# Encoder layers: attention, depthwise convolution module, chunk MLP and feed-forward blocks

A Trainium2 kernel in Tile, and a series of changes to it. Each change is traced through the code, then its result is given.

The kernel keeps the activations as eight tiles `x` of [P, NT], with channels on the partitions, and runs its projections on float32r high and low parts of weights and inputs. In `conv_module`, each of eight channel tiles is gated into a `_glu` tile, and its 31 depthwise taps are split between TensorE, which multiplies shifted copies by diagonal blocks, and VectorE with ScalarE, which accumulate the rest in `_cv`. `join` adds both parts, `squares` forms column sums and sums of squares by matmuls with `ones`, and a layer norm with Silu follows. The string `CORDER`, under `tc.manual_schedule`, orders the steps on ScalarE, VectorE, GpSimd and TensorE. Semaphores and buffer slots come from the framework, which gives a tile its slot at the first write and frees it after the last access.

## The inputs

The reference program's inputs, by name, type and shape:

~~~text
x_prompt: float32 [1, 512, 1024]
x_sample: float32 [1, 64, 1024]
cache_attn_k: float32 [2, 1, 128, 4, 64]
cache_attn_v: float32 [2, 1, 128, 4, 64]
state_conv: float32 [1, 1, 30, 1024]
state_ffn_conv: float32 [4, 1, 2, 5632]
rel_bias_table: float32 [32, 16]
norm_gain: float32 [4, 4, 1024]
attn_w_qkv: float32 [2, 1024, 1536]
attn_b_qkv: float32 [2, 1536]
attn_w_o: float32 [2, 1024, 1024]
attn_b_o: float32 [2, 1024]
attn_sinks: float32 [2, 16]
conv_w_pw1: float32 [1, 1024, 2048]
conv_b_pw1: float32 [1, 2048]
conv_w_dw: float32 [1, 31, 1024]
conv_b_dw: float32 [1, 1024]
conv_ln_g: float32 [1, 1024]
conv_ln_b: float32 [1, 1024]
conv_w_pw2: float32 [1, 1024, 1024]
conv_b_pw2: float32 [1, 1024]
cmlp_w_in: float32 [1, 1024, 4096]
cmlp_b_in: float32 [1, 4096]
cmlp_ln_g: float32 [1, 2048]
cmlp_ln_b: float32 [1, 2048]
cmlp_w_s: float32 [1, 4, 128, 128]
cmlp_b_s: float32 [1, 4, 128]
cmlp_w_out: float32 [1, 2048, 1024]
cmlp_b_out: float32 [1, 1024]
ffn_w_up: float32 [4, 1024, 5632]
ffn_w_dw: float32 [4, 3, 5632]
ffn_b_dw: float32 [4, 5632]
ffn_w_down: float32 [4, 2816, 1024]
~~~

## The kernel

This version passes the check below. Parts that the changes do not touch are left out, as marked.

~~~python
from contextlib import ExitStack
import concourse.bass as bass
import concourse.tile as tile
from concourse import mybir
from concourse.masks import make_identity
from concourse._compat import with_exitstack
F32 = mybir.dt.float32
F32R = mybir.dt.float32r
I32 = mybir.dt.int32
AF = mybir.ActivationFunctionType
ALU = mybir.AluOpType
AX = mybir.AxisListType
PSUM = bass.MemoryType.PSUM
DRAM = bass.MemoryType.DRAM
P = 128
D = 1024
KD = 8
NT = 576
HALF = ((0, 256), (256, 320))
FF = 2816
NF = 22
NEG = -1.0e30
APART = 1
CPACKS = (5, 4, 4, 4, 4, 4, 3, 3)
CORDER = (
    "R0 H2 R08 y0 R1 y1 R2 t1 H2 t0 i1 h2 g1 y2 r1 i0 l2 b1 C1 l2 g0 h2 d1 r0 d1 b0 x2 v0 l2 v1 l2 d0 x2 d03 C0 d0 x2 d04 "
    "x2 d0 t2 d1 i2 g2 d1 e1 H3 t2 e1 d1 i2 g2 e1 d1 b2 H3 d1 e0 d1 h3 d1 e0 d12 e0 d1 h3 e0 d12 e0 l32 e1 C2 j0 l3 x3 j1 "
    "l3 d2 x3 d24 x3 t3 H4 d2 i3 d22 x3 d2 H4 d22 h4 d2 e2 l42 e2 d2 H5 h4 d2 e2 l42 e2 g3 H5 y5 t3 r2 h5 x4 j2 v2 l5 i3 l5 "
    "g3 H6 h5 x4 y3 y7 b3 l52 C3 r3 t4 x4 v3 d3 i4 g4 d33 x4 h6 d34 x5 H6 t4 d3 i4 g4 x5 d3 b4 C4 d32 h6 d3 e3 t5 d3 e3 i5 "
    "g5 y4 e3 l62 e3 l62 r4 H7 j3 x5 v4 d43 H7 d4 m0 d4 h7 d4 l72 d4 W0 x5 n1 d42 u0 x6 h7 l7 z1 l7 z3 t5 W1 q1 d4 q3 z0 i5 "
    "d4 q0 z2 g5 x6 d4 b5 C5 d4 d5 r5 t6 q2 v5 d5 i6 x6 g6 d54 x6 O0 d54 e4 O1 t6 e4 d5 i6 g6 e5 d52 e5 d5 o0 e5 o0 o1 W2 "
    "e5 o1 d4 w5 b6 y6 d6 e4 W3 j5 e4 d6 z5 d6 w4 d6 C6 d6 x7 j4 d6 z4 d6 x7 d63 x7 d6 t7 d6 i7 g7 d6 x7 O2 d64 e6 O3 t7 d6 "
    "i7 e6 g7 o2 b7 e6 o2 d7 q4 C7 d7 w6 d7 r7 d7 r6 d7 q5 v6 j6 v7 d7 z6 d7 q6 d76 e7 d72 e7 d7 e7 d72 w7 o32 j7 z7 q7 K0"
)
AORDER = (
    "h00 l002 x00 h01 x00 t00 l01 i00 l01 B00 B01 x01 t00 h02 i00 l022 x01 t01 i01 h03 l03 S00 l03 S00 x02 m002 t01 h10 "
    "m002 n00 i01 l10 S01 e00 S01 l10 x02 e00 m01 e00 m01 e00 t02 m01 f00 i02 m01 h11 n01 r00 a00 S02 g00 a00 e01 t02 S02 "
    "g00 x03 e01 m022 i02 l11 e01 m02 h12 m02 T00 n02 t03 S03 e01 l11 S03 f01 x03 m03 i03 m03 P00 r01 e02 m03 g01 m03 e02 "
    "n03 g01 e02 l12 e03 l12 V00 e03 x10 a012 o002 t03 e03 w00 i03 w00 e03 T01 t10 x10 f03 P01 r03 a03 i10 g03 a03 e02 g03 "
    "f02 h13 r02 a02 g02 a02 T03 l13 g02 T01 P03 t10 S04 P01 T03 l13 S05 i10 V01 m04 m05 P03 m05 T02 o01 m04 o01 S05 n04 "
    "T02 P02 w01 S06 w01 e04 m05 S06 P02 m05 x11 n05 e04 m062 f04 e05 r04 B02 e05 m062 e05 g04 V02 n06 e05 t11 f05 a04 e06 "
    "V03 r05 a05 o02 g05 a05 o02 T04 e06 x11 g05 w022 o032 P04 w03 e06 w03 e06 f06 O00 r06 T05 a06 g06 T04 a06 S07 P05 t11 "
# ... lines 43 to 56 left out
BORDER = {
    "xf": (
        "L0 L1 E0 Q0 D0 E1 w0 L2 c04 Q1 c04 L3 c0 E2 l0 Q2 l0 d0 w1 E3 L4 V0 Q3 X0 l1 H0 S0 l1 G0 E4 L5 N0 Q4 V1 V2 X1 P0 "
        "w2 L6 E5 X2 V3 S1 X3 S2 L7 V4 H1 X4 H2 N1 H3 N2 S3 P0 N3 H4 P1 A0 E6 S4 N4 w3 P0 P1 E7 P0 P1 V5 P0 P1 V6 Q5 P2 V7 "
        "P1 Q6 P2 X5 P3 Q7 P2 X6 P3 H5 G0 X7 S5 N5 S6 P2 l2 P3 S7 P2 H6 P3 l2 A0 H7 l3 P2 F0 P0 P3 l3 a0 P1 I0 N6 B0 N7 j0 "
        "P0 j0 P2 r0 P0 r0 Z0 j05 P3 j0 P2 j0 P3 r02 J0 r05 P3 v0 R0 x0 Z3 q0 v1 s0 v2 P1 h0 x1 Z2 v3 s1 P1 n0 h1 Z1 x2 n1 "
        "U3 h2 U0 e0 s2 U3 x3 U0 U2 n2 s3 U1 v4 h3 U0 x4 U1 n3 U2 s4 v5 U1 h4 U0 v6 U2 n4 g0 v7 x5 U2 x6 U0 s5 U2 x7 h5 U3 "
        "e1 s6 U1 s7 U3 n5 h6 g0 h7 n6 U3 n7 o0 U1 U3 O0 U1 k02 U0 k02 U1 k02 U0 k02 U1 k0 K0 U0 M0 U2 U3 f0 U2 U3 U2 f1"
    ),
    "vf": (
        "L0 D0 E0 Q0 L1 c0 w0 c08 l02 w1 d0 L2 E1 V0 Q1 V1 X0 X1 H0 l1 H1 l1 S0 S1 V2 w2 V3 X2 N0 E2 N1 H2 P0 P1 X3 P0 Q2 "
        "N2 P1 S2 G0 V4 H3 X4 S3 P0 V5 P1 F0 V6 A0 H4 N3 I0 V7 w3 N4 P0 P1 X5 P0 S4 P1 X6 P2 H5 X7 P3 P2 H6 j0 P3 j0 P2 N5 "
        "H7 P3 P2 N6 S5 P3 P0 N7 S6 P3 P0 j0 S7 P3 j02 P1 j0 A0 j03 P3 l2 a0 J0 l2 l3 B0 P3 l3 P2 P0 Z0 r05 Z3 r04 v0 P2 R0 "
        "x0 P2 v1 s0 P1 P2 x1 h0 Z2 v2 q0 x2 h1 P1 Z1 n0 s1 n1 s2 U1 h2 e0 U2 U1 n2 U2 v3 U0 x3 U1 U0 v4 s3 U2 v5 h3 g0 x4 "
        "n3 h4 U0 x5 U3 s4 U1 n4 h5 U0 v6 s5 U1 x6 U0 v7 h6 U2 x7 U3 s6 n5 U2 s7 U3 n6 h7 U1 e1 g0 n7 U1 o0 U2 U1 O0 U0 k02 "
        "U3 k02 U0 k02 U3 k02 U0 k0 K0 U3 M0 U2 U3 f0 U2 U3 f1"
    ),
    "fv": (
        "L0 L1 E0 Q0 D0 E1 w0 L2 c04 Q1 c04 L3 c0 E2 l0 Q2 l0 d0 w1 E3 L4 V0 Q3 X0 l1 S0 H0 l1 L5 N0 E4 V1 P1 w2 X1 G0 E5 "
        "L6 V2 H1 X2 Q4 V3 H2 X3 L7 N1 S1 H3 N2 E6 S2 S3 N3 P1 w3 V4 P0 P1 X4 P0 P1 V5 P0 H4 X5 A0 S4 V6 P3 H5 X6 P2 P0 S5 "
        "N4 P2 P3 H6 N5 P2 P3 Q5 V7 P2 P3 Q6 E7 P1 P3 S6 X7 P1 Q7 P3 N6 P2 H7 P0 l2 G0 S7 N7 P0 l2 F0 A0 l3 P1 a0 I0 l3 P1 "
        "j0 B0 j02 P0 j0 P2 j0 P3 j02 P2 j0 P3 j0 P2 r0 J0 r06 Z3 r02 v0 x0 R0 v1 s0 P0 x1 Z0 q0 v2 h0 Z1 x2 s1 n0 h1 Z2 v3 "
        "h2 n1 s2 U3 e0 U0 U3 U0 x3 U2 e1 U1 s3 U2 h3 U1 n2 g0 n3 U0 v4 U3 x4 U0 v5 U3 s4 x5 U2 h4 U1 v6 s5 U2 n4 h5 U1 x6 "
        "U3 n5 s6 U0 v7 h6 U2 x7 U0 U3 n6 h7 U2 s7 U0 n7 U3 U0 U3 U1 g0 U1 o0 U2 U1 O0 U2 U1"
    ),
    "fm": (
        "L0 L1 E0 Q0 D0 E1 w0 L2 c04 Q1 c04 L3 c0 E2 l0 Q2 l0 d0 w1 E3 L4 V0 Q3 X0 V1 S0 X1 H0 G0 l1 S1 H1 N0 L5 E4 N1 Q4 "
        "l1 P0 w2 L6 E5 V2 X2 Q5 V3 S2 L7 X3 H2 E6 S3 N2 H3 l2 Q6 P0 P1 N3 A0 w3 E7 P1 V4 P0 P1 X4 Q7 P0 P2 V5 S4 P1 G0 V6 "
        "H4 X5 P2 X6 S5 P3 P2 N4 F0 P3 V7 P2 S6 P0 X7 I0 H5 l2 S7 P2 P1 H6 N5 A0 l3 H7 P1 a0 P2 l3 P3 P0 B0 N6 N7 P3 P0 j0 "
# ... lines 86 to 100 left out
FTAIL = 8
MLAG = 2
LTAIL = 3
LNLAG = 2
OUTER = 3
SP1 = 2
EV = 3
OPART = 3
FLAG = 2
POOLW = 2
WCUT = 512
LT = 384
BUCKETS = {
# ... lines 114 to 131 left out
):
    nc = tc.nc
    V, S, G, T = nc.vector, nc.scalar, nc.gpsimd, nc.tensor
    def pool(name, bufs=1, **kw):
        return ctx.enter_context(tc.tile_pool(name=name, bufs=bufs, **kw))
# ... lines 137 to 149 left out
    def mm_tile(name):
        return mmp.tile([P, 512], F32, tag="mm", name=name)
    def ms_tile(name):
        return msp.tile([P, 512], F32, tag="ms", name=name)
    def h_tile(name, dt=F32R):
        return hp.tile([P, NT], dt, tag="h", name=name)
    def b_tile(name, shape, dt=F32):
        return bp.tile(shape, dt, tag="b", name=name)
    def u_tile(name, shape, dt=F32):
        return up.tile(shape, dt, tag="ub", name=name)
    def w_tile(name, shape, dt=F32):
        return wp.tile(shape, dt, tag="t", name=name)
    def dram(ap, off, dims):
        return bass.AP(ap.tensor, ap.offset + off, dims)
    ident = cp.tile([P, P], F32, tag="ident", name="ident")
    make_identity(nc, ident)
    ident4 = cp.tile([P, 32], F32, tag="ident4", name="ident4")
# ... lines 167 to 170 left out
    ones = cp.tile([P, P], F32, tag="ones", name="ones")
    G.memset(ones, 1.0)
    thirty2 = cp.tile([P, 1], F32, tag="thirty2", name="thirty2")
    G.memset(thirty2, 1.0 / 32)
    def columns(name, pieces, n, tile_pool=None, tag="ct", bufs=2):
        pt = ms_tile(f"{name}_ps")
        ct = (tile_pool or sp).tile([P, n], F32, tag=tag, bufs=bufs, name=name)
        at, group, used, stage = 0, [], 0, None
        cuts = []
        for src, rows in pieces:
            done = 0
            while done < rows:
                take = min(rows - done, P - used)
                cuts.append((src, done, take, at, used))
                done += take
                used += take
                if used == P:
                    at, used = at + P, 0
        starts = sorted({c[3] for c in cuts})
        for a in starts:
            stage = w_tile(f"{name}_r{a}", [P, P])
            m = 0
            for src, done, take, at_, used_ in cuts:
                if at_ == a:
                    to = stage[used_ : used_ + take]
                    if len(src.shape) == 3:
                        to = to.rearrange("r (a b) -> r a b", a=src.shape[1])
                    nc.sync.dma_start(to, src[done : done + take])
                    m = max(m, used_ + take)
            T.transpose(pt[:, a : a + m], stage[:m], ident[:m, :m])
        S.copy(ct, pt[:, :n])
        return ct
# ... lines 203 to 205 left out
    def staged(name, load, shape):
# ... lines 207 to 209 left out
        st = stp.tile([P, 1024], F32, tag="st", name=f"{name}_f")
# ... lines 211 to 215 left out
    def weights(name, load, shape, eng=V):
        return split_weights(staged(name, load, shape), eng)
    def split_weights(stage, eng=V):
        name, n, st, view = stage
        hi = whp.tile([P, 1024], F32R, tag="wh", name=f"{name}_h")
        lo = wlp.tile([P, 1024], F32R, tag="wl", name=f"{name}_l")
# ... lines 222 to 232 left out
    def lo_eng(n):
        return V if n >= POOLW else None
    def rows_cols(w, k0, nk, c0, ncol):
        return w[k0 * P : (k0 + nk) * P, c0 : c0 + ncol].rearrange("(k p) c -> p k c", p=P)
    def wload(name, w, k0, nk, c0, ncol, eng=V):
        def load(st):
            nc.sync.dma_start(st, rows_cols(w, k0, nk, c0, ncol))
# ... lines 240 to 247 left out
    def bank(name, m=P, n=512):
        made = []
        def get():
            if not made:
                made.append(mm_tile(name)[:m, :n])
            return made[0]
        return get
    class Product:
        def __init__(self, bank, items, w=0):
            self.bank, self.items, self.w = bank, items, w
        def all(self):
            mm3(self.bank(), self.items)
# ... lines 260 to 266 left out
        def step(self, k):
            mm3(self.bank(), self.items, k, k + 1)
# ... lines 269 to 274 left out
    def rsqrt_steps(name, ps, n, scale, eps):
        def narrow(tag, dt=F32):
            return sp.tile([P, 5], dt, tag=f"rq_{tag}", name=f"{name}_{tag}")[:, :n]
        v, b = narrow("v"), narrow("b", I32)
        y = b.bitcast(F32)
        t, u, z, w, o, s1, s2 = (narrow(tag) for tag in ("t", "u", "z", "w", "o", "s1", "s2"))
        return o, [
            lambda: V.tensor_scalar(v, ps, scale, eps, ALU.mult, ALU.add),
            lambda: V.tensor_scalar(b, v.bitcast(I32), -0.5, 1597463007.0, ALU.mult, ALU.add),
            lambda: V.tensor_tensor(t, y, y, ALU.mult),
            lambda: V.scalar_tensor_tensor(u, t, -0.5 * 0.375, v, ALU.mult, ALU.mult),
            lambda: V.scalar_tensor_tensor(z, u, 1.5 * 0.375, y, ALU.add, ALU.mult),
            lambda: V.tensor_tensor(s1, z, z, ALU.mult),
            lambda: V.scalar_tensor_tensor(s2, s1, 1.0 / 0.375**2, v, ALU.mult, ALU.mult),
            lambda: V.scalar_tensor_tensor(w, s2, 10.0 / 3.0, s2, ALU.subtract, ALU.mult),
            lambda: V.scalar_tensor_tensor(o, w, 5.0, z, ALU.add, ALU.mult),
        ]
# ... lines 292 to 297 left out
        def __init__(self, name, hf, ps=None):
            self.ps, self.hf, self.first = ms_tile(f"{name}_c") if ps is None else ps, hf, True
        def add(self, parts, last, weight=None):
            columns = [(0, P, 0, 0), (0, P, 1, P)] + [(0, 64, 2, 256), (64, 64, 2, 192)] * self.hf
            ops = [(t, c) for t in parts for c in columns]
            for q, (t, (o, m, j, a)) in enumerate(ops):
                T.matmul(self.ps[o : o + m, j : j + 1], t[:, a : a + m], (ones if weight is None else weight)[:, :1], start=self.first, stop=(last and q >= len(ops) - 1 - self.hf))
                self.first = False
# ... lines 306 to 308 left out
    def spread(name, r, hf, ps=None, upper=False):
# ... lines 310 to 315 left out
        return ps[:, : HALF[hf][1]]
    def half(t, hf):
        a, n = HALF[hf]
        return t[:, a : a + n]
    class Squares:
# ... lines 321 to 323 left out
        def add(self, src, eng=None):
            def square(q):
                if eng:
                    eng.tensor_tensor(q, src, src, ALU.mult)
                else:
                    S.activation(q, src, AF.Square)
            if self.n == 0:
                square(self.acc)
            else:
                q = self.new(f"{self.name}_sq{self.n}", [P, 320])[:, : HALF[self.hf][1]]
                square(q)
                if self.n < KD - self.apart:
                    G.tensor_tensor(self.acc, self.acc, q, ALU.add)
                else:
                    self.parts.append(q)
            self.n += 1
        def begin(self):
            self.rows = RowSums(self.name, self.hf)
            self.rows.add(self.parts[:-1], False)
            self.parts = self.parts[-1:]
        def sums(self):
            self.rows = self.rows or RowSums(self.name, self.hf)
            return self.rows.all(self.parts)
        @property
        def ps(self):
            return self.rows.ps
    class BankSums:
        def __init__(self, name, acc, hf, new, tag=ms_tile):
            self.name, self.acc, self.hf, self.new, self.tag = name, half(acc, hf), hf, new, tag
            self.n, self.parts, self.ps = 0, [], None
        def add(self, src):
            q = self.new(f"{self.name}_sq{self.n + len(self.parts)}", [P, 320])[:, : HALF[self.hf][1]]
            S.activation(q, src, AF.Square)
            self.parts.append(q)
        def flush(self):
# ... lines 359 to 364 left out
            self.parts = []
        def copy(self):
            S.copy(self.acc, self.ps[:, : HALF[self.hf][1]])
        def sums(self):
            rows = RowSums(self.name, self.hf, self.ps)
            rows.add([self.acc], True, thirty2)
            return self.ps[:, : 2 + self.hf]
    x = [xp.tile([P, NT], F32, tag=f"x{t}", name=f"x{t}") for t in range(KD)]
    class Norm:
        def __init__(self, i, s):
# ... lines 375 to 379 left out
            self.acc = cp.tile([P, NT], F32, tag="accx", name=f"{n}_acc")
            self.R = cp.tile([P, NT], F32, tag="R", name=f"{n}_R")
            self.r, self.sq = [None, None], [None, None]
        def high(self, t, hf):
            S.activation(half(self.hi[t], hf), half(x[t], hf), AF.Copy, scale=gain(self.i, self.s, t))
        def low(self, t, hf):
            V.scalar_tensor_tensor(half(self.lo[t], hf), half(x[t], hf), gain(self.i, self.s, t), half(self.hi[t], hf).bitcast(F32), ALU.mult, ALU.subtract)
        def square(self, t, hf, eng=None):
            if self.sq[hf] is None:
                if (self.i, self.s) == (layers[0], 0):
                    self.sq[hf] = Squares(f"{self.name}_{hf}", self.acc, hf, 0)
                else:
                    self.sq[hf] = BankSums(f"{self.name}_{hf}", self.acc, hf, w_tile, ms_tile if hf else mm_tile)
            self.sq[hf].add(half(x[t], hf), *(eng,) * (eng is not None))
# ... lines 394 to 397 left out
        def spread(self, hf):
            S.copy(half(self.R, hf), spread(f"{self.name}_{hf}", self.r[hf], hf, self.sq[hf].ps))
# ... lines 400 to 403 left out
        def pair(self, k, hf):
            return half(self.hi[k], hf), half(self.lo[k], hf)
# ... lines 406 to 409 left out
    class Output:
        def __init__(self, i, s, bias=None):
# ... lines 412 to 414 left out
            acc = cp.tile([P, NT], F32, tag="accy", name=f"{self.name}_acc")
# ... lines 416 to 418 left out
        def psum(self, m, hf):
            return mm_tile(f"{self.name}_p{m}_{hf}")[:, : HALF[hf][1]]
        def evacuate(self, m, hf, ps, first, last, square=True):
            ys = half(self.y[m], hf)
            if not first:
# ... lines 424 to 432 left out
        def scale_steps(self, hf):
            self.r[hf], steps = rsqrt_steps(f"{self.name}_{hf}", self.sq[hf].sums(), 2 + hf, 1.0 / D, 1e-6)
            return steps
        def block(self, name, wchunk, per, kt, first, last, tail=4, m0=0):
            for m0 in range(m0, KD, per):
                wh, wl = wchunk(m0)
# ... lines 439 to 457 left out
    CONV_ENGINES = {mybir.EngineType.Activation, mybir.EngineType.DVE, mybir.EngineType.Pool, mybir.EngineType.PE}
# ... lines 459 to 461 left out
    ENGINES = {mybir.EngineType.DVE, mybir.EngineType.PE}
    def between(out, n, begun):
# ... lines 464 to 467 left out
        at = {}
        def part(hf, j):
            made = parts[hf]
            while sum(len(p[0]) for p in made) <= j:
                made.append(next(begun[len(made)]))
            return [q for p in made for q in p[0]][j]
# ... lines 474 to 481 left out
        def do(kind, t):
            hf = int(kind.islower())
            ys, xs = half(out.y[t], hf), half(x[t], hf)
            if kind == "L":
                evacuations[t] = late[t]()
            elif kind == "E":
                evacuations[t](square=False)
            elif kind == "Q":
                out.sq[1].add(half(out.y[out.left[t][0]], 1))
            elif kind == "G":
                out.sq[1].flush()
            elif kind == "F":
                out.sq[1].copy()
            elif kind in "DI":
                chains["cj"["DI".index(kind)]] = out.scale_steps("DI".index(kind))
            elif kind in "BO":
                chains["rk"["BO".index(kind)]] = n.rms_steps("BO".index(kind))
            elif kind in "cjrk":
                chains[kind].pop(0)()
            elif kind in "dJ":
                hf = "dJ".index(kind)
                rb[hf] = spread(f"{out.name}_{hf}", out.r[hf], hf, out.sq[hf].ps)
            elif kind == "w":
                load(t)
            elif kind == "l":
                lows[t].pop(0)()
            elif kind in "Vv":
                V.tensor_tensor(ys, rb[hf], ys, ALU.mult)
            elif kind in "Xx":
                V.scalar_tensor_tensor(xs, ys, gain(out.i, out.s, t), xs, ALU.mult, ALU.add)
            elif kind in "Hh":
                n.high(t, hf)
            elif kind in "Ss":
                n.square(t, hf)
            elif kind in "Nn":
                n.low(t, hf)
            elif kind in "Ag":
                n.sq[hf].flush()
            elif kind in "ao":
                n.sq["ao".index(kind)].copy()
            elif kind in "RK":
                hf = "RK".index(kind)
                rb[n, hf] = spread(f"{n.name}_{hf}", n.r[hf], hf, n.sq[hf].ps)
            elif kind in "qM":
                hf = "qM".index(kind)
                S.copy(half(n.R, hf), rb[n, hf])
            elif kind == "P":
                part(0, t).early(times("P", t))
            elif kind == "Z":
                part(0, t).late()
            elif kind == "U":
                part(1, t).step(times("U", t))
            else:
                parts["ef".index(kind)][t][1]()
# ... lines 536 to 613 left out
    FBLK = ((0, 2), (2, 4), (6, 4), (10, 4), (14, 4), (18, 4))
    def ffn(i):
# ... lines 616 to 619 left out
        fo = sp.tile([P, 2, 2, 44], F32, tag="fo", bufs=1, name=f"f{i}_fo")
# ... lines 621 to 623 left out
        def pair(p):
# ... lines 625 to 630 left out
            def begin():
                for q in range(2):
                    c = q * NF + p
                    ub.append(up.tile([P, 580], F32, tag="ub", name=f"{n}_ub{q}"))
# ... lines 635 to 665 left out
        def block(b):
            k0, nk = FBLK[b]
            last = b == len(FBLK) - 1
            def wchunk(m0):
                return wload(f"f{i}_d{b}_{m0}", w_down, k0, nk, m0 * P, 256)
            def kt(k, hf):
# ... lines 672 to 689 left out
        for s, dst in ((0, p_ffn_conv), (1, s_ffn_conv)):
            pt = ms_tile(f"f{i}_fo{s}")
            T.transpose(pt[:88, :P], fo[:, s].rearrange("p t c -> p (t c)"), ident)
            rows = sp.tile([88, P], F32, tag="forow", bufs=1, name=f"f{i}_fr{s}")
# ... lines 694 to 696 left out
    def relative_bias():
        if rel:
            return rel[0]
        table = cp.tile([32, 16], F32, tag="table", name="table")
# ... lines 701 to 707 left out
        bias_1 = dp.tile([16, LT], F32, tag="bias1", name="bias_1")
        nc.sync.dma_start(bias_1, bsb)
        bias_r = dp.tile([P, 16 * LT], F32, tag="biasr", name="bias_r")
# ... lines 711 to 713 left out
    def attention(i, j, late=False):
# ... lines 715 to 719 left out
        ct = sp.tile([P, 18], F32, tag="ct", name=f"{n}_ct")
        vb = sp.tile([P, 256], F32, tag="mix", name=f"{n}_vb")
        sink = sp.tile([P, 2, 16], F32, tag="sink", name=f"{n}_sink")
        nsink = sp.tile([P, 2, 16], F32, tag="nsink", name=f"{n}_nsink")
# ... lines 724 to 860 left out
        class Unit:
# ... lines 862 to 876 left out
            def narrow(self, tag):
                return sp.tile([P, 4], F32, tag=tag, bufs=3, name=f"{self.name}_{tag}")[:, : self.nh]
# ... lines 879 to 934 left out
            def keep(self):
                k, nh = self.next("P"), self.nh
                pp, kn = self.turned[k]
                pT = up.tile([P, 512], F32, tag="ub", name=f"{self.name}_pt{k}")
                S.copy(pT[:kn, : nh * P], pp[:kn, : nh * P])
                self.pT.append((pT, kn))
            def values(self):
                p, b, w = self.p, self.b, self.nh // 2 * P
                self.po = mm_tile(f"{self.name}_o")
                for k, (pT, kn) in enumerate(self.pT):
# ... lines 945 to 948 left out
                    for s in range(2):
                        hd = (2 * p + s) * 64
                        T.matmul(self.po[64 * s : 64 * s + 64, :w], v[:kn, hd : hd + 64], pT[:kn, s * w : (s + 1) * w], start=(k == 0), stop=(k == self.nkb - 1))
            def columns(self, kind):
                q = self.next(kind)
                w = 64 if self.smp else P
                return (self.p, 2 * self.c + q), self.po[:, q * w : (q + 1) * w], slice(self.b * P, self.b * P + w)
# ... lines 956 to 960 left out
            def low(self):
                o, src, at = self.columns("w")
                V.tensor_tensor(o_lo[o][:, at], src, o_hi[o][:, at].bitcast(F32), ALU.subtract)
        def output_load(p, m0):
            def load(st):
                for s in range(2):
# ... lines 967 to 986 left out
        def unit(u):
            if u not in units:
                units[u] = Unit(u)
            return units[u]
        def do(kind, at):
            if kind in "hlxti":
                o = divmod(at, 10)
                if kind == "l":
                    lows[o].pop(0)()
                else:
                    {"h": query_weights, "x": query, "t": query_turn, "i": query_bias}[kind](*o)
            elif kind == "B":
                load_bias(at)
            elif kind == "O":
                split(("o", at), *output_load(0, 2 * at))
            elif kind == "z":
                lows["o", at].pop(0)()
            elif kind == "Y":
                output_product(at)
            elif kind == "y":
                output_sum(at)
            else:
                t = unit(at)
                {
                    "S": t.scores, "m": t.maxima, "n": t.shift, "e": t.exp, "f": t.exp_sink, "r": t.reciprocals, "a": t.scale_vector,
                    "g": t.scale_gpsimd, "T": t.turn, "P": t.keep, "V": t.values, "o": t.high, "w": t.low,
                }[kind]()
# ... lines 1014 to 1018 left out
        yield
        def wchunk(m0):
            return weights(*output_load(1, m0))
        out.block(f"{n}_o", wchunk, 2, output_tile(1), False, True, tail=8)
        yield out
    NB = 606
    def conv_module(i, j):
        n = f"v{i}"
        rows = lambda a, k: (a[j].rearrange("(c p) -> c p", p=P), k)
        packs, at = [], 296
        four = {}
        for c, np_ in enumerate(CPACKS):
            four[c] = at
            for q in range(4):
                at += np_
                packs.append((dram(conv_w_dw[j], c * P + q * 32, [[4 * D, np_], [D, 4], [1, 32]]), np_))
        ct = columns(f"{n}_ct", [rows(conv_b_pw1, 16), rows(conv_b_dw, 8), rows(conv_ln_g, 8), rows(conv_ln_b, 8), rows(conv_b_pw2, 8), (conv_w_dw[j].rearrange("w (c p) -> (w c) p", p=P), 248), *packs], at)
        wt = ct[:, 48:296].rearrange("p (w c) -> p w c", c=8)
        pm = w_tile(f"{n}_pm", [P, P])
        V.tensor_copy(pm.rearrange("p (r s) -> p r s", s=4), ident.rearrange("p (s r) -> p r s", s=4))
        pps = ms_tile(f"{n}_tp_ps")
        T.matmul(pps[:, : at - 296], pm, ct[:, 296:at], start=True, stop=True)
        tp = sp.tile([P, at - 296], F32, tag="tp", bufs=1, name=f"{n}_tp")
        S.copy(tp, pps[:, : at - 296])
        stt = columns(f"{n}_st", [(state_conv[j, 0].rearrange("w (c p) -> (w c) p", p=P), 240)], 240, tag="mix").rearrange("p (w c) -> p w c", c=8)
        gl, po = {}, []
        halves, place = {}, {}
        ngain = sp.tile([P, 8], F32, tag="ngain", bufs=1, name=f"{n}_ngain")
        V.tensor_scalar(ngain, ct[:, 24:32], -1.0, None, ALU.mult)
        ds = {}
        yield
        def weights_in(c, q, eng):
            return wload(f"{n}_{c}_w{q}", conv_w_pw1[j], 0, KD, q * D + c * P, P, eng)
        def begin_gated(c):
            g = gl[c] = b_tile(f"{n}_{c}_glu", [P, 636])
            G.memset(g[:, 0:30], 0.0)
            G.tensor_copy(g[:, 542:572], stt[:, :, c])
        class Gated:
            def __init__(self, c, hf, ws):
                self.c, self.hf, self.m = c, hf, f"{n}_{c}"
                self.ps = [bank(f"{self.m}_p{hf}{q}", n=HALF[hf][1]) for q in range(2)]
                self.products = [Product(self.ps[q], h.products(ws[q], hf)) for q in range(2)]
            def turn(self):
                self.t = []
                for q in range(2):
                    self.t.append(up.tile([P, 320], F32, tag="ub", name=f"{self.m}_t{self.hf}{q}")[:, : HALF[self.hf][1]])
                    V.tensor_tensor(self.t[q], self.ps[q](), half(h.R, self.hf), ALU.mult)
            def sigmoid(self):
                S.activation(self.t[1], self.t[1], AF.Sigmoid, bias=ct[:, 8 + self.c : 9 + self.c])
            def gate(self):
                c, g = self.c, gl[self.c]
                for to, a, e in ((30, 0, 256), (572, 256, 320))[: 1 + self.hf]:
                    to += 256 * self.hf * (a == 0)
                    V.scalar_tensor_tensor(g[:, to : to + e - a], self.t[0][:, a:e], ct[:, c : c + 1], self.t[1][:, a:e], ALU.add, ALU.mult)
            def all(self):
                self.turn()
                self.sigmoid()
                self.gate()
        def pointwise(c):
# ... lines 1078 to 1082 left out
            for hf in range(2):
                half_ = Gated(c, hf, ws)
                if hf:
                    halves[c] = [None, half_]
                    place.update({(kind, c): 1 for kind in "tig"})
                yield half_.products, half_.all
        cuts = ((0, 256), (256, NB))
        class Tile:
            def __init__(self, c):
                self.c = c
                self.m = f"{n}_{c}"
                self.packs = CPACKS[c]
                self.te = 4 * self.packs
                self.k = {"e": 0, "d": self.te}
            @property
            def g(self):
                return gl[self.c]
            def copies(self):
                w = NB + self.te - 4
                self.cp = [b_tile(f"{self.m}_g{q}", [P, w]) for q in range(4)]
                for q in range(4):
                    src = self.g[32 * q : 32 * q + 32, 0:w]
                    nc.sync.dma_start(self.cp[q], bass.AP(src.tensor, src.offset, [src.ap[0], [1, 4], [1, w]]))
            def diagonals(self):
                self.dg = []
                for q in range(2):
                    o, np_ = four[self.c] - 296 + 2 * q * self.packs, 2 * self.packs
                    t = h_tile(f"{self.m}_dg{q}", F32)[:, : np_ * 32].rearrange("p (n m) -> p n m", m=32)
                    V.tensor_tensor(t, ident4[:, None, :].to_broadcast([P, np_, 32]), tp[:, o : o + np_, None].to_broadcast([P, np_, 32]), ALU.mult)
                    self.dg += [t[:, : self.packs], t[:, self.packs :]]
            def tap(self, kind):
                k = self.k[kind]
                self.k[kind] += 1
                return k, wt[:, k, self.c : self.c + 1], self.g[:, k : k + NB]
            def vector(self):
                k, w, g = self.tap("d")
                if k == self.te:
                    self.cv = b_tile(f"{self.m}_cv", [P, NB])
                    S.activation(self.cv, g, AF.Identity, bias=ct[:, 16 + self.c : 17 + self.c], scale=w)
                else:
                    V.scalar_tensor_tensor(self.cv, g, w, self.cv, ALU.mult, ALU.add)
            def tensor(self):
                k = self.k["e"]
                self.k["e"] += 1
                if k == 0:
                    self.pc = [mm_tile(f"{self.m}_pc{z}") for z in range(2)]
                for z, (a, e) in enumerate(cuts):
                    for q in range(4):
                        T.matmul(
                            self.pc[z][32 * q : 32 * q + 32, : e - a], self.dg[q][:, k], self.cp[q][:, a + 4 * k : e + 4 * k],
                            start=(k == 0), stop=(self.c < 4 and k == self.packs - 1),
                        )
            def tensor_end(self):
                pc = self.pc
                T.matmul(pc[0][:, :256], ident, about[:, :256], start=False, stop=True)
                T.matmul(pc[1][:, :256], ident, about[:, 256:512], start=False, stop=False)
                T.matmul(pc[1][:, 286:350], ident, about[:, 512:], start=False, stop=True)
            def join(self):
                d = b_tile(f"{self.m}_d", [P, NT])
                ds[self.c] = d
                for z, b, a, e in ((0, 0, 0, 256), (1, 0, 256, 512), (1, 286, 542, NB)):
                    t0 = a - 30 * (a == 542)
                    V.tensor_tensor(d[:, t0 : t0 + e - a], self.pc[z][:, b : b + e - a], self.cv[:, a:e], ALU.add)
            def state(self):
                c, g = self.c, self.g
                if c % 2 == 0:
                    po.append(sp.tile([30, 2, 256], F32, tag="mix", name=f"{n}_po{c}"))
                self.pt = pt = ms_tile(f"{self.m}_ro")
                T.transpose(pt[:30, 0:P], g[:, 512:542], ident)
                T.transpose(pt[:30, P : 2 * P], g[:, 606:636], ident)
            def rows(self):
                c, pt = self.c, self.pt
                S.copy(po[c // 2][:, :, (c % 2) * P : (c % 2 + 1) * P], pt[:30, : 2 * P].rearrange("p (a b) -> p a b", a=2))
                if c % 2:
                    for s, dst in ((0, p_conv), (1, s_conv)):
                        nc.sync.dma_start(dst[j, 0][:, (c // 2) * 256 : (c // 2 + 1) * 256], po[c // 2][:, s])
            def square(self):
                self.sq = u_tile(f"{self.m}_sq", [P, NT])
                S.activation(self.sq, ds[self.c], AF.Square)
            def squares(self):
                if not squared:
                    sums.append(mm_tile(f"{n}_sums"))
                for z, (a, e) in enumerate(((0, 256), (256, NT))):
                    for at, t in enumerate((ds[self.c], self.sq)):
                        g = 64 * z + 32 * at
                        T.matmul(
                            sums[0][g : g + 32, : e - a], ones[:, :32], t[:, a:e],
                            start=(not squared), stop=(len(squared) == KD - 1),
                        )
                squared.add(self.c)
        def centre():
            ps = [mm_tile(f"{n}_f{hf}")[:, : HALF[hf][1]] for hf in range(2)]
            for hf in range(2):
                for at, d in enumerate(ds.values()):
                    T.matmul(ps[hf], ones, half(d, hf), start=(at == 0), stop=(at == len(ds) - 1))
            yield
            for hf in range(2):
                S.mul(half(about, hf), ps[hf], -1.0 / (len(ds) * P))
            yield
            for d in ds.values():
                V.tensor_tensor(d, d, about, ALU.add)
            yield
        squared = set()
        h = Norm(i, 0)
        h.keep = True
        begun = [pointwise(c) for c in range(2)]
        yield h, begun
        for g in begun:
            finish(g)
        r_steps = h.rest
        about = b_tile(f"{n}_about", [P, NT])
        sums = []
        tiles, ws, out_ws, lows, steps = {}, {}, {}, {}, []
        def tile_of(c):
            if c not in tiles:
                tiles[c] = Tile(c)
            return tiles[c]
        stages = []
        def load(*args):
            name, w, k0, nk, c0, ncol = args
            stages.append(staged(name, lambda st: nc.sync.dma_start(st, rows_cols(w, k0, nk, c0, ncol)), [nk, ncol]))
        def split(key, weights):
            n0 = len(pending)
            weights.append(split_weights(stages.pop(0), None))
            lows.setdefault(key, []).extend(pending[n0:])
            del pending[n0:]
        asked = {}
        def do(kind, c):
            if kind == "K":
                S.activation(sp.tile([P, 1], F32, tag="mu", name=f"{n}_silu"), ones[:, :1], AF.Silu)
            elif kind == "R":
                if c == 0:
                    r_steps.pop(0)()
                elif c == 1:
                    steps.append(spread(f"{h.name}_1", h.r[1], 1))
                else:
                    S.copy(half(h.R, 1), steps.pop())
            elif kind in "mnu":
                if kind == "m":
                    steps.append(centre())
                next(steps[0])
            elif kind == "H":
                q = asked[c] = asked.get(c, -1) + 1
                load(f"{n}_{c}_w{q}", conv_w_pw1[j], 0, KD, q * D + c * P, P)
            elif kind == "h":
                split(c, ws.setdefault(c, []))
            elif kind == "l":
                lows[c].pop(0)(V)
            elif kind == "W":
                load(f"{n}_w2{c}", conv_w_pw2[j], 0, KD, c * P, P)
            elif kind == "O":
                split(("o", c), out_ws.setdefault(c, []))
            elif kind == "o":
                lows["o", c].pop(0)(V)
            elif kind == "x":
                hs = halves.setdefault(c, [])
                if not hs:
                    begin_gated(c)
                if not hs or not hs[-1].products:
                    hs.append(Gated(c, len(hs), ws[c]))
                hs[-1].products.pop(0).all()
            elif kind in "tig":
                at = place.get((kind, c), 0)
                place[kind, c] = at + 1
                {"t": Gated.turn, "i": Gated.sigmoid, "g": Gated.gate}[kind](halves[c][at])
            else:
                t = tile_of(c)
                {
                    "b": t.vector, "C": t.copies, "d": t.vector, "e": t.tensor, "y": t.diagonals, "w": t.tensor_end,
                    "j": t.join, "r": t.state, "v": t.rows, "z": t.square, "q": t.squares,
                }[kind]()
        with tc.manual_schedule(engines=CONV_ENGINES):
            for step in CORDER.split():
                count, step = (int(step[2:]) if step[2:] else 1), step[:2]
                for _ in range(count):
                    do(step[0], int(step[1]))
        out = Output(i, 1, ct[:, 40:48])
        c_hi = [h_tile(f"{n}_chi{c}") for c in range(KD)]
        c_lo = [h_tile(f"{n}_clo{c}") for c in range(KD)]
        def wchunk(m0):
            if m0 in out_ws:
                return out_ws[m0][0]
            return wload(f"{n}_w2{m0}", conv_w_pw2[j], 0, KD, m0 * P, P)
        def kt(k, hf):
            return half(c_hi[k], hf), half(c_lo[k], hf)
        with tc.manual_schedule(engines={*ENGINES, mybir.EngineType.Activation}):
            rb, db, chains, dr = {}, {}, [], {}
            both = b_tile(f"{n}_both", [P, 320])
            for hf in range(2):
                S.copy(both[64 * hf : 64 * hf + 64, : HALF[hf][1]], sums[0][64 * hf : 64 * hf + 64, : HALF[hf][1]])
            ps = ms_tile(f"{n}_both_t")
            for q in range(2):
                T.transpose(ps[:, q * P : (q + 1) * P], both[:, q * P : (q + 1) * P], ident)
            T.transpose(ps[:, 320:384], both[64:128, 192:320], ident[64:128, 64:128])
            for hf in range(2):
                nb = 2 + hf
                s1, s2 = (ps[:, : nb * P].rearrange("p (b c) -> p b c", c=P)[:, :, at + 64 * hf] for at in (0, 32))
                dm, d2, vr, dr[hf] = (sp.tile([P, 3], F32, tag=tag, name=f"{n}_{tag}{hf}")[:, :nb] for tag in ("dm", "d2", "vr", "dr"))
                r, steps_ = rsqrt_steps(f"{n}_s{hf}", vr, nb, 1.0 / D, 1e-5)
                rb[hf] = r
                chains.append([
                    lambda dm=dm, s1=s1: V.tensor_scalar(dm, s1, 1.0 / D, None, ALU.mult),
                    lambda dm=dm, s1=s1, d2=d2: V.tensor_tensor(d2, dm, s1, ALU.mult),
                    lambda vr=vr, s2=s2, d2=d2: V.tensor_tensor(vr, s2, d2, ALU.subtract),
                    *steps_,
                    lambda dm=dm, r=r, t=dr[hf]: V.tensor_tensor(t, dm, r, ALU.mult),
                ])
            run_all(chains[0])
            def spread_both(hf):
                ps = [ms_tile(f"{n}_rd{hf}")] if hf == 0 else [mm_tile(f"{n}_rd{hf}{q}") for q in range(2)]
                for q, to in enumerate((rb, dr)):
                    at = 256 * q * (hf == 0)
                    db[hf, q] = spread("", to[hf], hf, ps[-q * hf][:, at : at + HALF[hf][1]], True)
            spread_both(0)
            work = []
            def centred(c, hf):
                t = w_tile(f"{n}_n{c}{hf}", [P, 320])[:, : HALF[hf][1]]
                V.tensor_tensor(t, db[hf, 0], half(ds[c], hf), ALU.mult)
                if len(work) >= LNLAG:
                    low()
                V.tensor_tensor(t, db[hf, 1], t, ALU.subtract)
                S.activation(t, t, AF.Silu, bias=ct[:, 32 + c : 33 + c], scale=ngain[:, c : c + 1])
                S.copy(half(c_hi[c], hf), t)
                work.append((t, c, hf))
                for step in chains[1][:2]:
                    step()
                del chains[1][:2]
            def low():
                t, c, hf = work.pop(0)
                V.tensor_tensor(half(c_lo[c], hf), t, half(c_hi[c], hf).bitcast(F32), ALU.subtract)
            def products(ms, hf, k):
                for m in ms:
# ... lines 1315 to 1318 left out
            def evacuate(ms, hf):
                for m in ms:
                    out.evacuate(m, hf, po[m, hf], True, True)
            po = {}
            todo = [(c, hf) for hf in range(2) for c in range(KD)]
# ... lines 1324 to 1347 left out
    def chunk_mlp(i, j):
# ... lines 1349 to 1351 left out
        wsT = sp.tile([P, 4, P], F32, tag="mix", name=f"{n}_wsT")
# ... lines 1353 to 1359 left out
        bsb = sp.tile([P, 4, P], F32, tag="mix", name=f"{n}_bsb")
        nc.sync.dma_start(bsb, dram(cmlp_b_s[j], 0, [[0, P], [128, 4], [1, 128]]))
        wsum = sp.tile([P, 4, P], F32, tag="mix2", bufs=1, name=f"{n}_wsum")
# ... lines 1363 to 1367 left out
        stats = sp.tile([P, 5, 4, 6], F32, tag="bn", bufs=1, name=f"{n}_bn")
# ... lines 1369 to 1399 left out
        mv = sp.tile([P, 5, 2], F32, tag="mv", bufs=1, name=f"{n}_mv")
# ... lines 1401 to 1405 left out
        nm = sp.tile([P, 5], F32, tag="nm5", bufs=1, name=f"{n}_nm")
# ... lines 1407 to 1425 left out
        def u_tile(c):
            m = f"{n}_u{c}"
            w = wload(f"{m}_w", w_in, 0, KD, c * P, P)
            us[c] = u = up.tile([P, NT], F32, tag="ub", name=m)
            for hf in range(2):
                ps = mm_tile(f"{m}_p{hf}")[:, : HALF[hf][1]]
                mm3(ps, [((w[0][:, k], w[1][:, k]), h.pair(k, hf)) for k in range(KD)])
                V.tensor_tensor(half(u, hf), ps, half(h.R, hf), ALU.mult)
            S.activation(u, u, AF.Gelu_apprx_tanh, bias=ct[:, c : c + 1])
        def gate_tile(c):
            m, g, u = f"{n}_u{c}", c // 4, us[c]
            gate = up.tile([P, NT], F32, tag="ub", name=f"{m}_g")
            shift = sp.tile([P, P], F32, tag="shift", name=f"{m}_t")
# ... lines 1439 to 1458 left out
        MBLK = ((0, 2), (2, 2), (4, 2), (6, 2), (8, 4), (12, 4))
        def block(b):
            k0, nk = MBLK[b]
            last = b == len(MBLK) - 1
            per = 8 // nk
            def wchunk(m0):
                return wload(f"{n}_wo{b}{m0}", w_out, k0, nk, m0 * P, per * P)
            def kt(k, hf):
# ... lines 1467 to 1531 left out
_INS = [
# ... lines 1533 to 1538 left out
_OUTS = [
# ... lines 1540 to 1549 left out
def kernel(**inputs):
# ... lines 1551 to 1555 left out
    for name in _INS:
        a = np.ascontiguousarray(inputs[name])
        arrays[f"in_{name}_dram"] = a
        args.append(nc.dram_tensor(f"in_{name}_dram", a.shape, mybir.dt.from_np(a.dtype), kind="ExternalInput").ap())
    a = _onehot()
    arrays["onehot_dram"] = a
    args.append(nc.dram_tensor("onehot_dram", a.shape, F32, kind="ExternalInput").ap())
    for i, shape in enumerate(_OUTS):
        args.append(nc.dram_tensor(f"out_{i}_dram", shape, F32, kind="ExternalOutput").ap())
# ... lines 1565 to 1569 left out
~~~

## The check

Each version is built for the chip and then run in the instruction-level simulator with its race detector on. The run must end, and the outputs must be finite and agree with the reference within bounds. A version can fail by a data race (a PSUM bank conflict among them), a semaphore race, a deadlock, NaN or inf, wrong values, a read of memory that it has not written, or a refusal by the build. The simulator fills memory that was never written with NaN and refuses most reads of bytes that still belong to an earlier tile. Tile gives a tile its slot at its first write; tiles of one tag take their slots in the order in which the code first writes them, while other ready work may be reordered; a deadlock over slots is found when the kernel is built.

## Change 1, to the kernel above

~~~diff
--- before.py
+++ after.py
@@ -1161,12 +1161,11 @@
                 S.activation(self.sq, ds[self.c], AF.Square)
             def squares(self):
                 if not squared:
-                    sums.append(mm_tile(f"{n}_sums"))
+                    sums.extend(mm_tile(f"{n}_sums{hf}") for hf in range(2))
                 for z, (a, e) in enumerate(((0, 256), (256, NT))):
                     for at, t in enumerate((ds[self.c], self.sq)):
-                        g = 64 * z + 32 * at
                         T.matmul(
-                            sums[0][g : g + 32, : e - a], ones[:, :32], t[:, a:e],
+                            sums[z][64 * at : 64 * at + 64, : e - a], ones[:, :64], t[:, a:e],
                             start=(not squared), stop=(len(squared) == KD - 1),
                         )
                 squared.add(self.c)
~~~

The sums and the sums of squares in `squares()` now go to one `mm_tile` per half, each sum on 64 partitions, instead of sharing `sums[0]` in 32-partition groups. Two things are to be checked: whether two `sums` tiles held to the end leave enough slots of tag "mm" for the steps between, and whether every later read of `sums` takes the tile, partitions and columns that `squares()` writes.

`mm_tile` makes [P, 512] F32 tiles, one PSUM bank each. Both `sums` tiles are first written by the first q step, `q1`. Later all four `e5` stand between `e4` steps, so two `pc` tiles of channel tile 4, two of tile 5 and two `sums` are live: six banks of eight. What decides does not depend on this count.

`squares()` writes `sums[0]` only with z = 0: sums on partitions 0 to 63, sums of squares on 64 to 127, all in columns 0 to 255. The reader still takes `sums[0][64 * hf : 64 * hf + 64, : HALF[hf][1]]`. With hf = 0 that is 256 written columns. With hf = 1 it is 320, so `S.copy` reads columns 256 to 319 of partitions 64 to 127, which nothing wrote for this tile. The bytes still belong to the slot's earlier tile, and the read is refused.

A second fault follows: for half 0, index 32 now selects a sum, not a sum of squares. Only the later `chains[0]` steps use it, so the copy is met first.

Verdict: it reads memory that it has not written, or goes out of bounds.

Result: the version read memory that it had not written, or went out of bounds.

~~~text
RuntimeError: Attempt to read data for psum tensor v1_sums0_9389 (id: 442) accessed memory that's potentially conflicting with
  - v1_3_pc1_9201 (line 151, id: 435)
~~~

## Change 2, to the kernel above

This one passes the check and is taken as given; a later change starts from it.

~~~diff
--- before.py
+++ after.py
@@ -21,16 +21,16 @@
 NF = 22
 NEG = -1.0e30
 APART = 1
-CPACKS = (5, 4, 4, 4, 4, 4, 3, 3)
+CPACKS = (5, 5, 5, 4, 4, 4, 4, 4)
 CORDER = (
-    "R0 H2 R08 y0 R1 y1 R2 t1 H2 t0 i1 h2 g1 y2 r1 i0 l2 b1 C1 l2 g0 h2 d1 r0 d1 b0 x2 v0 l2 v1 l2 d0 x2 d03 C0 d0 x2 d04 "
-    "x2 d0 t2 d1 i2 g2 d1 e1 H3 t2 e1 d1 i2 g2 e1 d1 b2 H3 d1 e0 d1 h3 d1 e0 d12 e0 d1 h3 e0 d12 e0 l32 e1 C2 j0 l3 x3 j1 "
-    "l3 d2 x3 d24 x3 t3 H4 d2 i3 d22 x3 d2 H4 d22 h4 d2 e2 l42 e2 d2 H5 h4 d2 e2 l42 e2 g3 H5 y5 t3 r2 h5 x4 j2 v2 l5 i3 l5 "
-    "g3 H6 h5 x4 y3 y7 b3 l52 C3 r3 t4 x4 v3 d3 i4 g4 d33 x4 h6 d34 x5 H6 t4 d3 i4 g4 x5 d3 b4 C4 d32 h6 d3 e3 t5 d3 e3 i5 "
-    "g5 y4 e3 l62 e3 l62 r4 H7 j3 x5 v4 d43 H7 d4 m0 d4 h7 d4 l72 d4 W0 x5 n1 d42 u0 x6 h7 l7 z1 l7 z3 t5 W1 q1 d4 q3 z0 i5 "
-    "d4 q0 z2 g5 x6 d4 b5 C5 d4 d5 r5 t6 q2 v5 d5 i6 x6 g6 d54 x6 O0 d54 e4 O1 t6 e4 d5 i6 g6 e5 d52 e5 d5 o0 e5 o0 o1 W2 "
-    "e5 o1 d4 w5 b6 y6 d6 e4 W3 j5 e4 d6 z5 d6 w4 d6 C6 d6 x7 j4 d6 z4 d6 x7 d63 x7 d6 t7 d6 i7 g7 d6 x7 O2 d64 e6 O3 t7 d6 "
-    "i7 e6 g7 o2 b7 e6 o2 d7 q4 C7 d7 w6 d7 r7 d7 r6 d7 q5 v6 j6 v7 d7 z6 d7 q6 d76 e7 d72 e7 d7 e7 d72 w7 o32 j7 z7 q7 K0"
+    "R0 H2 R08 y0 R1 y3 R2 t0 H2 y2 i0 h2 t1 g0 i1 l2 r0 b0 C0 l2 v0 g1 h2 d0 r1 b1 x2 l2 v1 l2 d02 x2 d03 H3 d0 x2 t2 d0 "
+    "i2 g2 d0 H3 e0 d0 h3 y1 e0 d1 e0 C1 l3 e0 l3 d1 h3 e0 d1 x2 j0 l32 d1 x3 d1 t2 d1 H4 i2 g2 x3 d1 b2 d1 d2 C2 r2 t3 x3 "
+    "v2 d2 i3 h4 d23 x3 d24 H4 e1 d2 g3 e1 d1 e1 t3 d1 e2 i3 g3 e2 l4 h4 l4 e2 b3 y4 H5 e2 l42 e2 d3 e1 j2 H5 e1 d3 h5 r3 "
+    "d3 x4 j1 v3 C3 l52 h5 d3 x4 d3 l52 d3 x4 t4 d3 i4 d32 H6 x4 d34 H6 e3 d3 e3 h6 y6 g4 e3 l6 e3 t4 l6 i4 x5 h6 j3 H7 g4 "
+    "l6 b4 r4 l6 x5 d4 v4 C4 d43 x5 t5 d4 i5 g5 d4 x5 h7 d42 l7 H7 l7 d4 m0 t5 d4 i5 W0 g5 d4 b5 d4 h7 r5 d4 e4 n1 C5 l7 e4 "
+    "v5 l7 u0 e42 w4 d4 z3 z1 d5 x6 z0 j4 z2 d5 W1 d5 q2 d5 q0 z4 d5 q4 d5 q1 d5 x6 d53 x6 t6 d5 i6 g6 d52 x6 O0 d5 y5 o02 "
+    "x7 O1 y7 W2 t6 o1 i6 o1 e5 g6 W3 e5 b6 d6 e5 d6 e5 d6 w5 C6 d62 x7 j5 d6 z5 d6 x7 t7 d6 i7 g7 d62 x7 O2 d6 o22 d6 e6 "
+    "O3 t7 e6 d6 i7 o3 e6 o3 e6 g7 d6 b7 w6 C7 d7 q3 d7 r7 d7 r6 q5 d7 v6 v7 d77 e7 d72 e7 d7 e7 j6 e7 z6 w7 q6 j7 z7 q7 K0"
 )
 AORDER = (
     "h00 l002 x00 h01 x00 t00 l01 i00 l01 B00 B01 x01 t00 h02 i00 l022 x01 t01 i01 h03 l03 S00 l03 S00 x02 m002 t01 h10 "
@@ -1032,12 +1032,13 @@
             for q in range(4):
                 at += np_
                 packs.append((dram(conv_w_dw[j], c * P + q * 32, [[4 * D, np_], [D, 4], [1, 32]]), np_))
-        ct = columns(f"{n}_ct", [rows(conv_b_pw1, 16), rows(conv_b_dw, 8), rows(conv_ln_g, 8), rows(conv_ln_b, 8), rows(conv_b_pw2, 8), (conv_w_dw[j].rearrange("w (c p) -> (w c) p", p=P), 248), *packs], at)
+        ct = columns(f"{n}_ct", [rows(conv_b_pw1, 16), rows(conv_b_dw, 8), rows(conv_ln_g, 8), rows(conv_ln_b, 8), rows(conv_b_pw2, 8), (conv_w_dw[j].rearrange("w (c p) -> (w c) p", p=P), 248)], 296)
+        ctp = columns(f"{n}_ctp", packs, at - 296, wp, "t", None)
         wt = ct[:, 48:296].rearrange("p (w c) -> p w c", c=8)
         pm = w_tile(f"{n}_pm", [P, P])
         V.tensor_copy(pm.rearrange("p (r s) -> p r s", s=4), ident.rearrange("p (s r) -> p r s", s=4))
         pps = ms_tile(f"{n}_tp_ps")
-        T.matmul(pps[:, : at - 296], pm, ct[:, 296:at], start=True, stop=True)
+        T.matmul(pps[:, : at - 296], pm, ctp, start=True, stop=True)
         tp = sp.tile([P, at - 296], F32, tag="tp", bufs=1, name=f"{n}_tp")
         S.copy(tp, pps[:, : at - 296])
         stt = columns(f"{n}_st", [(state_conv[j, 0].rearrange("w (c p) -> (w c) p", p=P), 240)], 240, tag="mix").rearrange("p (w c) -> p w c", c=8)
@@ -1245,6 +1246,8 @@
                 at = place.get((kind, c), 0)
                 place[kind, c] = at + 1
                 {"t": Gated.turn, "i": Gated.sigmoid, "g": Gated.gate}[kind](halves[c][at])
+                if kind == "g" and at:
+                    tile_of(c).copies()
             else:
                 t = tile_of(c)
                 {
~~~

## Change 3, to the kernel above

~~~diff
--- before.py
+++ after.py
@@ -30,7 +30,7 @@
     "g5 y4 e3 l62 e3 l62 r4 H7 j3 x5 v4 d43 H7 d4 m0 d4 h7 d4 l72 d4 W0 x5 n1 d42 u0 x6 h7 l7 z1 l7 z3 t5 W1 q1 d4 q3 z0 i5 "
     "d4 q0 z2 g5 x6 d4 b5 C5 d4 d5 r5 t6 q2 v5 d5 i6 x6 g6 d54 x6 O0 d54 e4 O1 t6 e4 d5 i6 g6 e5 d52 e5 d5 o0 e5 o0 o1 W2 "
     "e5 o1 d4 w5 b6 y6 d6 e4 W3 j5 e4 d6 z5 d6 w4 d6 C6 d6 x7 j4 d6 z4 d6 x7 d63 x7 d6 t7 d6 i7 g7 d6 x7 O2 d64 e6 O3 t7 d6 "
-    "i7 e6 g7 o2 b7 e6 o2 d7 q4 C7 d7 w6 d7 r7 d7 r6 d7 q5 v6 j6 v7 d7 z6 d7 q6 d76 e7 d72 e7 d7 e7 d72 w7 o32 j7 z7 q7 K0"
+    "i7 e6 g7 o2 b7 e6 o2 d7 q4 C7 d7 w6 d7 r7 d7 r6 d7 q5 v6 j6 v7 d7 z6 d7 q6 d76 e7 d72 e7 d7 e7 d72 w7 o32 j72 z72 q72"
 )
 AORDER = (
     "h00 l002 x00 h01 x00 t00 l01 i00 l01 B00 B01 x01 t00 h02 i00 l022 x01 t01 i01 h03 l03 S00 l03 S00 x02 m002 t01 h10 "
@@ -1137,10 +1137,13 @@
                 T.matmul(pc[0][:, :256], ident, about[:, :256], start=False, stop=True)
                 T.matmul(pc[1][:, :256], ident, about[:, 256:512], start=False, stop=False)
                 T.matmul(pc[1][:, 286:350], ident, about[:, 512:], start=False, stop=True)
-            def join(self):
-                d = b_tile(f"{self.m}_d", [P, NT])
-                ds[self.c] = d
+            def join(self, hf=None):
+                if hf != 1:
+                    ds[self.c] = b_tile(f"{self.m}_d", [P, NT])
+                d = ds[self.c]
                 for z, b, a, e in ((0, 0, 0, 256), (1, 0, 256, 512), (1, 286, 542, NB)):
+                    if hf not in (None, z):
+                        continue
                     t0 = a - 30 * (a == 542)
                     V.tensor_tensor(d[:, t0 : t0 + e - a], self.pc[z][:, b : b + e - a], self.cv[:, a:e], ALU.add)
             def state(self):
@@ -1156,20 +1159,25 @@
                 if c % 2:
                     for s, dst in ((0, p_conv), (1, s_conv)):
                         nc.sync.dma_start(dst[j, 0][:, (c // 2) * 256 : (c // 2 + 1) * 256], po[c // 2][:, s])
-            def square(self):
-                self.sq = u_tile(f"{self.m}_sq", [P, NT])
-                S.activation(self.sq, ds[self.c], AF.Square)
-            def squares(self):
+            def square(self, hf=None):
+                if hf != 1:
+                    self.sq = u_tile(f"{self.m}_sq", [P, NT])
+                part = (lambda t: t) if hf is None else (lambda t: half(t, hf))
+                S.activation(part(self.sq), part(ds[self.c]), AF.Square)
+            def squares(self, hf=None):
                 if not squared:
                     sums.append(mm_tile(f"{n}_sums"))
                 for z, (a, e) in enumerate(((0, 256), (256, NT))):
+                    if hf not in (None, z):
+                        continue
                     for at, t in enumerate((ds[self.c], self.sq)):
                         g = 64 * z + 32 * at
                         T.matmul(
                             sums[0][g : g + 32, : e - a], ones[:, :32], t[:, a:e],
                             start=(not squared), stop=(len(squared) == KD - 1),
                         )
-                squared.add(self.c)
+                if hf != 0:
+                    squared.add(self.c)
         def centre():
             ps = [mm_tile(f"{n}_f{hf}")[:, : HALF[hf][1]] for hf in range(2)]
             for hf in range(2):
@@ -1208,9 +1216,7 @@
             del pending[n0:]
         asked = {}
         def do(kind, c):
-            if kind == "K":
-                S.activation(sp.tile([P, 1], F32, tag="mu", name=f"{n}_silu"), ones[:, :1], AF.Silu)
-            elif kind == "R":
+            if kind == "R":
                 if c == 0:
                     r_steps.pop(0)()
                 elif c == 1:
@@ -1245,6 +1251,10 @@
                 at = place.get((kind, c), 0)
                 place[kind, c] = at + 1
                 {"t": Gated.turn, "i": Gated.sigmoid, "g": Gated.gate}[kind](halves[c][at])
+            elif kind in "jzq" and c == KD - 1:
+                at = place.get((kind, c), 0)
+                place[kind, c] = at + 1
+                {"j": Tile.join, "z": Tile.square, "q": Tile.squares}[kind](tile_of(c), at)
             else:
                 t = tile_of(c)
                 {
@@ -1268,15 +1278,18 @@
         with tc.manual_schedule(engines={*ENGINES, mybir.EngineType.Activation}):
             rb, db, chains, dr = {}, {}, [], {}
             both = b_tile(f"{n}_both", [P, 320])
+            both_t = [ms_tile(f"{n}_both_t"), mm_tile(f"{n}_both_t1")]
             for hf in range(2):
-                S.copy(both[64 * hf : 64 * hf + 64, : HALF[hf][1]], sums[0][64 * hf : 64 * hf + 64, : HALF[hf][1]])
-            ps = ms_tile(f"{n}_both_t")
-            for q in range(2):
-                T.transpose(ps[:, q * P : (q + 1) * P], both[:, q * P : (q + 1) * P], ident)
-            T.transpose(ps[:, 320:384], both[64:128, 192:320], ident[64:128, 64:128])
+                ps = both_t[hf]
+                b = slice(64 * hf, 64 * hf + 64)
+                S.copy(both[b, : HALF[hf][1]], sums[0][b, : HALF[hf][1]])
+                for q in range(2 + hf):
+                    a = q * P if q < 2 else 192
+                    T.transpose(ps[:, q * P + 64 * hf : q * P + 64 * hf + 64], both[b, a : a + P], ident[b, b])
+            S.activation(sp.tile([P, 1], F32, tag="mu", name=f"{n}_silu"), ones[:, :1], AF.Silu)
             for hf in range(2):
                 nb = 2 + hf
-                s1, s2 = (ps[:, : nb * P].rearrange("p (b c) -> p b c", c=P)[:, :, at + 64 * hf] for at in (0, 32))
+                s1, s2 = (both_t[hf][:, : nb * P].rearrange("p (b c) -> p b c", c=P)[:, :, at + 64 * hf] for at in (0, 32))
                 dm, d2, vr, dr[hf] = (sp.tile([P, 3], F32, tag=tag, name=f"{n}_{tag}{hf}")[:, :nb] for tag in ("dm", "d2", "vr", "dr"))
                 r, steps_ = rsqrt_steps(f"{n}_s{hf}", vr, nb, 1.0 / D, 1e-5)
                 rb[hf] = r
~~~

The change runs `join`, `square` and `squares` of the last tile by halves, transposes the sums into two `both_t` tiles, and moves the Silu warm-up later. Two things are to be checked: whether the `start` and `stop` flags and `squared` still describe one accumulation per group of `sums[0]`, and whether `both_t[1]` gets a slot of tag "mm" and keeps it until `chains[1]` has read it.

Before `q7` runs, `squared` holds seven tiles. `squares(0)` issues its two matmuls with start False and stop True and adds nothing, because of `if hf != 0:`. `squares(1)` therefore still sees seven, stops its two groups, and then adds. `start` was set once per group, by `q1`. The four groups sit at partitions 0, 32, 64 and 96 of one bank; the Trainium skill's page "PSUM — Partial Sum Buffer" states that a start clears only the quadrants its matmul writes. Each group is one accumulation.

`both_t[1]` is first written by the hf = 1 transposes, in columns 64:128, 192:256 and 320:384. By then j7 and t7 have read the last `pc` and product tiles, so at most `sums[0]` is live with it. The e4 and e5 steps alone need five "mm" slots. `chains[1]` reads columns 64, 96, 192, 224, 320 and 352, all written.

Its third step, the last reader, runs in the second `centred` call. VectorE gets there needing only `db[0, 0]`, `db[0, 1]`, `ds` and earlier results, so a later "mm" tile waiting for the slot blocks nothing it waits for.

Verdict: it passes the check.

Result: the version passed the check.

## Change 4, on top of change 2

~~~diff
--- before.py
+++ after.py
@@ -1246,8 +1246,6 @@
                 at = place.get((kind, c), 0)
                 place[kind, c] = at + 1
                 {"t": Gated.turn, "i": Gated.sigmoid, "g": Gated.gate}[kind](halves[c][at])
-                if kind == "g" and at:
-                    tile_of(c).copies()
             else:
                 t = tile_of(c)
                 {
~~~

The change removes the call of `copies()` that followed each tile's last gate, so that only the C steps of `CORDER` make `self.cp`. Two things are to be checked: whether each tile's C step stands after its last g and before its first e, and whether the remaining first writes of tag "b" tiles can each get a slot in the order of `CORDER`.

Tiles 0 and 1 have one g step, since `place.update` starts them at 1; the others have two. `CORDER` reads `g0`, `C0`, first `e0` for tile 0, and `g1`, `C1` after the third `e0`, first `e1` for tile 1. For tiles 2 to 7 the second g also precedes the C step, and the C step precedes the first e. So each `self.cp` is made once, from the finished `g`, and every `tensor()` finds it.

At a first write, a tile counts as live if the code still has an access to it, in `CORDER` or after it. `C1` makes 12 live, `C2` 14 and `C7` 15. The fullest point is `C5`: `_d` of tiles 0 to 3, `about`, `_glu` and `_cv` of tiles 4 and 5, and eight copies, 17 in all.

The `CORDER` of the kernel above runs four `e5` before its last `e4`, with four `_d`, `about`, `_glu` 5 and 6, `_cv` 4 and 5 and eight copies alive, so the pool has at least 17 slots. Each first write waits only for accesses that stand before it.

Verdict: it passes the check.

Result: the version passed the check.

## Change 5, to the kernel above

~~~diff
--- before.py
+++ after.py
@@ -1032,12 +1032,13 @@
             for q in range(4):
                 at += np_
                 packs.append((dram(conv_w_dw[j], c * P + q * 32, [[4 * D, np_], [D, 4], [1, 32]]), np_))
-        ct = columns(f"{n}_ct", [rows(conv_b_pw1, 16), rows(conv_b_dw, 8), rows(conv_ln_g, 8), rows(conv_ln_b, 8), rows(conv_b_pw2, 8), (conv_w_dw[j].rearrange("w (c p) -> (w c) p", p=P), 248), *packs], at)
+        ct = columns(f"{n}_ct", [rows(conv_b_pw1, 16), rows(conv_b_dw, 8), rows(conv_ln_g, 8), rows(conv_ln_b, 8), rows(conv_b_pw2, 8), (conv_w_dw[j].rearrange("w (c p) -> (w c) p", p=P), 248)], 296)
+        ctp = columns(f"{n}_ctp", packs, at - 296, wp, "t", None)
         wt = ct[:, 48:296].rearrange("p (w c) -> p w c", c=8)
         pm = w_tile(f"{n}_pm", [P, P])
         V.tensor_copy(pm.rearrange("p (r s) -> p r s", s=4), ident.rearrange("p (s r) -> p r s", s=4))
         pps = ms_tile(f"{n}_tp_ps")
-        T.matmul(pps[:, : at - 296], pm, ct[:, 296:at], start=True, stop=True)
+        T.matmul(pps[:, : at - 296], pm, ctp, start=True, stop=True)
         tp = sp.tile([P, at - 296], F32, tag="tp", bufs=1, name=f"{n}_tp")
         S.copy(tp, pps[:, : at - 296])
         stt = columns(f"{n}_st", [(state_conv[j, 0].rearrange("w (c p) -> (w c) p", p=P), 240)], 240, tag="mix").rearrange("p (w c) -> p w c", c=8)
~~~

The change takes the packed taps out of `ct` and transposes them by a second `columns()` call into `ctp`, a tile of pool `wp` with tag "t", which the matmul with `pm` reads. Two things are to be checked: whether `ctp` holds the columns that `tp` and `four` index, and whether `ctp`, its stage tile and `pm` get slots of tag "t" without waiting on each other.

`CPACKS` sums to 31, so `packs` holds 32 pieces with 124 rows in all, and `at` ends at 420. `columns()` places them in order in one stage tile, since 124 is below 128, and transposes them to columns 0 to 123 of `ctp`. `tp` is at - 296 = 124 columns wide, and `diagonals()` starts at `four[self.c] - 296`, which is the same numbering. `ct` keeps 48 + 248 = 296 columns, and the highest one read is the end of `ct[:, 48:296]`.

A slot is taken at the first write. The order in tag "t" is the stage tile, by its DMAs; `ctp`, by `S.copy(ct, pt[:, :n])`; then `pm`. The stage's last reader is the transpose, which comes before that copy. `ctp` and `pm` are both held until the matmul into `pps`, so two slots are needed together.

The pool has at least three: in `centred`, with `LNLAG` 2, VectorE writes a third `t` before `low()` reads the first. `pm` therefore gets its slot while `ctp` is held, and the matmul frees both.

Verdict: it passes the check.

Result: the version passed the check.
